# Issue order of probability transposes, attention value products and output-projection terms in the two-layer attention and retention trunk

A Trainium2 kernel in Tile, reviewed for correctness before it was run.

## The reference

~~~python
import jax, jax.numpy as jnp
from jax import lax
import numpy as np
D_MODEL = 1024
BATCH = 1
SEQ = 2048
DEPTH = 2
CHUNK = 64
MIX_WIDTH = D_MODEL
ATT_HEADS = 8
ATT_HEAD_DIM = 64
ATT_WIDTH = ATT_HEADS * ATT_HEAD_DIM
LEFT_CHUNKS = 8
BAND = (LEFT_CHUNKS + 1) * CHUNK
REL_CLIP = 256
RET_HEADS = 4
RET_HEAD_DIM = 128
RET_WIDTH = RET_HEADS * RET_HEAD_DIM
SPLIT_WIDTHS = (ATT_WIDTH, ATT_WIDTH, ATT_WIDTH, ATT_WIDTH,
                RET_WIDTH, RET_WIDTH, RET_WIDTH, RET_WIDTH)
IN_WIDTH = sum(SPLIT_WIDTHS)
EPS = 1e-6
ROPE_BASE = 10000.0
NEG_INF = -1e30
kernel_name = "hybrid_chunked_attn_retention"
def rms_norm(x, gain=None):
    xf = x.astype(jnp.float32)
    y = xf * lax.rsqrt(jnp.mean(xf * xf, axis=-1, keepdims=True) + EPS)
    if gain is not None:
        y = y * gain.astype(jnp.float32)
    return y.astype(x.dtype)
def rotary_tables(positions, dim):
    inv_freq = 1.0 / (ROPE_BASE ** jnp.linspace(0.0, 1.0, dim // 2, dtype=jnp.float32))
    ang = positions.astype(jnp.float32)[:, None] * inv_freq[None, :]
    return jnp.cos(ang), jnp.sin(ang)
def apply_rotary(t, cos, sin):
    t1, t2 = jnp.split(t, 2, axis=-1)
    c = cos[None, :, None, :]
    s = sin[None, :, None, :]
    return jnp.concatenate([t1 * c - t2 * s, t1 * s + t2 * c], axis=-1)
def chunked_rel_attention(q, k, v, rel_bias):
    b, s, h, dh = q.shape
    nc = s // CHUNK
    qc = q.astype(jnp.float32).reshape(b, nc, CHUNK, h, dh)
    pad = ((0, 0), (LEFT_CHUNKS * CHUNK, 0), (0, 0), (0, 0))
    kp = jnp.pad(k.astype(jnp.float32), pad).reshape(b, nc + LEFT_CHUNKS, CHUNK, h, dh)
    vp = jnp.pad(v.astype(jnp.float32), pad).reshape(b, nc + LEFT_CHUNKS, CHUNK, h, dh)
    kb = jnp.concatenate([kp[:, j:j + nc] for j in range(LEFT_CHUNKS + 1)], axis=2)
    vb = jnp.concatenate([vp[:, j:j + nc] for j in range(LEFT_CHUNKS + 1)], axis=2)
    scores = jnp.einsum("bnqhd,bnkhd->bnhqk", qc, kb) * (dh ** -0.5)
    q_off = jnp.arange(CHUNK)[:, None] + LEFT_CHUNKS * CHUNK
    k_off = jnp.arange(BAND)[None, :]
    dist = q_off - k_off
    bias = rel_bias.astype(jnp.float32)[:, jnp.clip(dist, -REL_CLIP, REL_CLIP) + REL_CLIP]
    key_pos = (jnp.arange(nc)[:, None] - LEFT_CHUNKS) * CHUNK + k_off
    valid = (key_pos >= 0)[None, :, None, None, :]
    scores = jnp.where(valid, scores + bias[None, None], NEG_INF)
    p = jax.nn.softmax(scores, axis=-1)
    out = jnp.einsum("bnhqk,bnkhd->bnqhd", p, vb)
    return out.reshape(b, s, h * dh)
def chunkwise_retention(q, k, v, cos, sin):
    b, s, h, dk = q.shape
    dv = v.shape[-1]
    nc = s // CHUNK
    q = apply_rotary(q.astype(jnp.float32), cos, sin)
    k = apply_rotary(k.astype(jnp.float32), cos, sin) * (dk ** -0.5)
    v = v.astype(jnp.float32)
    log_g = jnp.log1p(-jnp.exp2(-5.0 - jnp.arange(h, dtype=jnp.float32)))
    idx = jnp.arange(CHUNK, dtype=jnp.float32)
    intra_decay = jnp.exp(jnp.abs(idx[:, None] - idx[None, :])[None] * log_g[:, None, None])
    k_decay = jnp.exp((CHUNK - 1 - idx)[None, :] * log_g[:, None])
    q_decay = jnp.exp((idx + 1.0)[None, :] * log_g[:, None])
    chunk_decay = jnp.exp(CHUNK * log_g)
    qc = q.reshape(b, nc, CHUNK, h, dk)
    kc = k.reshape(b, nc, CHUNK, h, dk)
    vc = v.reshape(b, nc, CHUNK, h, dv)
    att = jnp.einsum("bnihd,bnjhd->bnhij", qc, kc) * intra_decay[None, None]
    o_intra = jnp.einsum("bnhij,bnjhe->bnihe", att, vc)
    kv = jnp.einsum("bnjhd,hj,bnjhe->bnhde", kc, k_decay, vc)
    def step(state, kv_n):
        return state * chunk_decay[None, :, None, None] + kv_n, state
    _, states = lax.scan(step, jnp.zeros((b, h, dk, dv), jnp.float32), jnp.moveaxis(kv, 1, 0))
    states = jnp.moveaxis(states, 0, 1)
    o_inter = jnp.einsum("bnihd,hi,bnhde->bnihe", qc, q_decay, states)
    o = rms_norm(o_intra + o_inter)
    return o.reshape(b, s, h * dv)
def hybrid_layer(x, norm_gain, w_in, w_out, rel_bias, cos, sin):
    b, s, _ = x.shape
    hn = rms_norm(x, norm_gain)
    proj = hn @ w_in.astype(hn.dtype)
    cuts = list(np.cumsum(SPLIT_WIDTHS)[:-1])
    aq, ak, av, ag, rq, rk, rv, rg = jnp.split(proj, cuts, axis=-1)
    ya = chunked_rel_attention(aq.reshape(b, s, ATT_HEADS, ATT_HEAD_DIM),
                               ak.reshape(b, s, ATT_HEADS, ATT_HEAD_DIM),
                               av.reshape(b, s, ATT_HEADS, ATT_HEAD_DIM), rel_bias)
    yr = chunkwise_retention(rq.reshape(b, s, RET_HEADS, RET_HEAD_DIM),
                             rk.reshape(b, s, RET_HEADS, RET_HEAD_DIM),
                             rv.reshape(b, s, RET_HEADS, RET_HEAD_DIM), cos, sin)
    y = jnp.concatenate([ya * jax.nn.silu(ag.astype(jnp.float32)),
                         yr * jax.nn.silu(rg.astype(jnp.float32))], axis=-1).astype(x.dtype)
    return x + y @ w_out.astype(x.dtype)
def setup_inputs(seed: int = 0) -> dict:
    key = jax.random.key(seed)
    kx, kg, ki, ko, kb, kf = jax.random.split(key, 6)
    x = jax.random.normal(kx, (BATCH, SEQ, D_MODEL), jnp.float32)
    positions = jnp.arange(SEQ, dtype=jnp.int32)
    norm_gain = 1.0 + 0.02 * jax.random.normal(kg, (DEPTH, D_MODEL), jnp.float32)
    w_in = jax.random.normal(ki, (DEPTH, D_MODEL, IN_WIDTH), jnp.float32) * D_MODEL ** -0.5
    w_out = jax.random.normal(ko, (DEPTH, MIX_WIDTH, D_MODEL), jnp.float32) * MIX_WIDTH ** -0.5
    rel_bias = 0.1 * jax.random.normal(kb, (DEPTH, ATT_HEADS, 2 * REL_CLIP + 1), jnp.float32)
    final_gain = 1.0 + 0.02 * jax.random.normal(kf, (D_MODEL,), jnp.float32)
    return {"x": x, "positions": positions, "norm_gain": norm_gain, "w_in": w_in,
            "w_out": w_out, "rel_bias": rel_bias, "final_gain": final_gain}
def reference(x, positions, norm_gain, w_in, w_out, rel_bias, final_gain):
    cos, sin = rotary_tables(positions, RET_HEAD_DIM)
    for layer in range(DEPTH):
        x = hybrid_layer(x, norm_gain[layer], w_in[layer], w_out[layer], rel_bias[layer], cos, sin)
    return rms_norm(x, final_gain)
_drawn_inputs = setup_inputs
def setup_inputs(seed=0):
    import zlib
    import numpy as np
    out = dict(_drawn_inputs(seed))
    spreads = {}
    factors = {'rel_bias': 8.0, 'final_gain': 2.703}
    for name, (base, spread) in spreads.items():
        noise = np.random.default_rng([zlib.crc32(name.encode()), seed]).standard_normal(out[name].shape)
        drawn = base * np.exp(spread * noise) if base else spread * noise
        out[name] = __import__('jax').numpy.asarray(drawn.astype(out[name].dtype))
    for name, factor in factors.items():
        out[name] = (out[name] * factor).astype(out[name].dtype)
    return out
~~~

## The kernel before

This version passed the check below.

Parts that the change does not touch are left out, as marked.

~~~python
from contextlib import ExitStack
import concourse.bass as bass
import concourse.tile as tile
from concourse import mybir
from concourse.masks import make_identity
from concourse._compat import with_exitstack
F16 = mybir.dt.float16
BF16 = mybir.dt.bfloat16
F32 = mybir.dt.float32
I32 = mybir.dt.int32
AF = mybir.ActivationFunctionType
ALU = mybir.AluOpType
AX = mybir.AxisListType
PSUM = bass.MemoryType.PSUM
DRAM = bass.MemoryType.DRAM
P = 128
EPS = 1e-6
HALF_PI = 1.5707963267948966
RELW = 767
NEG = -1e20
LN_PSC = 10 * 0.6931471805599453
@with_exitstack
def hybrid_trunk(ctx: ExitStack, tc: tile.TileContext, x, pos, gain, gcol, w_in, w_out, rel, fgain,
                 invf, dmask, dcol, out):
    nc = tc.nc
    SEQ, D = x.shape
    DEPTH = w_in.shape[0]
    KT = D // P
    NT = SEQ // P
    NS = SEQ // 512
    NSW = 4
    act, dve, pool, pe, sp = nc.scalar, nc.vector, nc.gpsimd, nc.tensor, nc.sync
    E = mybir.EngineType
    ctx.enter_context(tc.manual_schedule(engines={E.PE, E.Activation, E.DVE, E.Pool}))
    cp = ctx.enter_context(tc.tile_pool(name="cp", bufs=1))
    b1 = ctx.enter_context(tc.tile_pool(name="b1", bufs=1))
    b2 = ctx.enter_context(tc.tile_pool(name="b2", bufs=2))
    b3 = ctx.enter_context(tc.tile_pool(name="b3", bufs=3))
    hp = ctx.enter_context(tc.tile_pool(name="hp", bufs=NS))
    w4 = ctx.enter_context(tc.tile_pool(name="w4", bufs=3))
    gp = ctx.enter_context(tc.tile_pool(name="gp", bufs=5))
    dp = ctx.enter_context(tc.tile_pool(name="dp", bufs=1, space=DRAM))
    psD = ctx.enter_context(tc.tile_pool(name="psD", bufs=2, space=PSUM))
    psS = ctx.enter_context(tc.tile_pool(name="psS", bufs=1, space=PSUM))
    psR = ctx.enter_context(tc.tile_pool(name="psR", bufs=4, space=PSUM))
    quarter = cp.tile([P, 1], F32, tag="warm", name="quarter")
    pool.memset(quarter, HALF_PI)
    rdc = cp.tile([P, 4], F32, tag="rdc", name="rdc")
    act.activation(rdc[:, 0:1], quarter, AF.Sin)
    ones = cp.tile([P, 1], BF16, tag="ones", name="ones")
    pool.memset(ones, 1.0)
    ident = cp.tile([P, P], F32, tag="ident", name="ident")
    make_identity(nc, ident)
    mhalf = cp.tile([P, 1], F32, tag="mhalf", name="mhalf")
    pool.memset(mhalf, -0.5)
    invf_sb = cp.tile([P, 1], F32, tag="invf", name="invf_sb")
    gsb = cp.tile([P, DEPTH * KT], F32, tag="gsb", name="gsb")
    dcs = cp.tile([P, 12], F32, tag="dcs", name="dcs")
    y_d = [dp.tile([P, D], F32, tag=f"y_d{t}", name=f"y_d{t}") for t in range(NT)]
    x_d = [dp.tile([P, D], F32, tag=f"x_d{t}", name=f"x_d{t}") for t in range(NT)]
    tab_d = [dp.tile([2, P, 512], F32, tag=f"tab{n}", name=f"tab{n}") for n in range(NS)]
    TWO_PI = 6.283185307179586
    P1 = TWO_PI * 4096.0
    PA, PB, PC, PD = 25600.0, 134.0, 1.921875, 84.0 / 16384.0
    PE_ = P1 - PA - PB - PC - PD
    QA = 6.28125
    QB = round((TWO_PI - QA) * 2.0 ** 21) / 2.0 ** 21
    QC = TWO_PI - QA - QB
    MAGIC = 12582912.0
    PI_CL = 3.14159250259399414
    def tables(ns, wk):
# ... lines 72 to 111 left out
        if len(ns) > 1:
            later(7, lambda: store(1, ns[1]))
        yield
    TAB_STEPS = 18
    class St:
        pass
    def norm_scale(sq, nm, ig=None, k=14):
        e = b2.tile([P, 1], I32, tag="p2e", name=f"e{nm}")
        s = b2.tile([P, 1], I32, tag="p2s", name=f"s{nm}", bufs=8)
        i = b2.tile([P, 1], I32, tag="p2i", name=f"i{nm}", bufs=12)
        dve.tensor_scalar(e, sq.bitcast(I32), 24, 23, op0=ALU.logical_shift_right, op1=ALU.logical_shift_left)
        dve.tensor_scalar(s, e, -1.0, float((190 + k) << 23), op0=ALU.mult, op1=ALU.add)
        dve.tensor_scalar(i, e, float((64 - k) << 23), None, op0=ALU.add)
        if ig is not None:
            dve.tensor_scalar(i.bitcast(F32), i.bitcast(F32), ig[:, 0:1], None, op0=ALU.mult)
        return s.bitcast(F32), i.bitcast(F32)
    gains = {}
    def gain_load(l):
        g = gains.setdefault(l, St())
        g.b = cp.tile([P, D], F32, tag="gb", name=f"gb{l}")
        in_turn(sp.dma_start(g.b, gain[l:l + 1, :].to_broadcast([P, D])))
    def gain_spread():
        b = gains[0].b
        for h in range(2):
            ps = psR.tile([P, 512], F32, tag="small", name=f"gb{h}")
# ... lines 137 to 139 left out
    def gain_scale(l):
        g = gains.setdefault(l, St())
        small = lambda tag, w=1, t=F32: b2.tile([P, w], t, tag=tag, name=f"{tag}{l}", bufs=1)
# ... lines 143 to 149 left out
        g.i = b2.tile([P, 1], F32, tag="gi", name=f"gi{l}")
# ... lines 151 to 162 left out
        g.m = b2.tile([P, 1], F32, tag="gm", name=f"gm{l}")
        g.e = b2.tile([P, 1], F32, tag="ge", name=f"ge{l}")
        g.s = b2.tile([P, 1], I32, tag="gv", name=f"gv{l}", bufs=1)
# ... lines 166 to 171 left out
    def mul_cols(tag, a, b, c, nm, bufs=3):
        t_ = b2.tile([P, 1], F32, tag=tag, name=f"{tag}{nm}", bufs=bufs)
        act.activation(t_, a, AF.Copy, scale=c)
        if b is not None:
            act.activation(t_, t_, AF.Copy, scale=b[:, 0:1])
        return t_
    hT = {}
    ring = {}
    def squares(xt, nm, junk):
        ss = b2.tile([P, 1], F32, tag="ss", name=f"ss{nm}", bufs=4)
        act.activation(junk, xt, AF.Square, accum_out=ss)
        return ss
    def rms_of(ss, m, e, nm):
        dve.tensor_scalar(ss, ss, m, e, op0=ALU.mult, op1=ALU.add)
        rs = b2.tile([P, 1], F32, tag="rs", name=f"rs{nm}", bufs=4)
        pool.tensor_tensor(rs, ss, mhalf, op=ALU.pow)
        return rs
    def hT_of(l, n):
        if (l, n) not in hT:
            hT[l, n] = (hp.tile([P, KT, 512], F16, tag="hTh", name=f"hTh{l}_{n}"),
                        hp.tile([P, KT, 512], F16, tag="hTl", name=f"hTl{l}_{n}"))
        return hT[l, n]
    def row_pair(nm):
        return (b2.tile([P, 1280], F16, tag="sc", name=f"rh{nm}")[:, 0:D],
                b2.tile([P, 1280], F16, tag="pq", name=f"rl{nm}")[:, 0:D])
    def rows_hi(rows, xt, s_=None):
        act.activation(rows[0], xt, AF.Copy, scale=1.0 if s_ is None else s_[:, 0:1])
    def rows_lo(rows, xt, s_=None):
        if s_ is None:
            dve.tensor_tensor(rows[1], xt, rows[0], op=ALU.subtract)
        else:
            dve.scalar_tensor_tensor(out=rows[1], in0=xt, scalar=s_[:, 0:1], in1=rows[0], op0=ALU.mult, op1=ALU.subtract)
    def transpose_rows(rows, dh, dl, turn=False):
        for d, r in ((dh, rows[0]), (dl, rows[1])):
            i = sp.dma_start_transpose(out=d, in_=r)
            if turn:
                in_turn(i)
    class Tok:
# ... lines 210 to 212 left out
        def sq(self):
            self.ss = b2.tile([P, 1], F32, tag="ss", name=f"ss{self.nm}", bufs=4)
# ... lines 215 to 221 left out
        def tr(self):
            self.pt = []
            for h in range(2):
                pt = psR.tile([P, KT // 2, P], F32, tag="small", name=f"pt{self.nm}_{h}")
                for kt in range(KT // 2):
                    c = (h * KT // 2 + kt) * P
                    pe.transpose(pt[:, kt, :], self.x[:, c:c + P], ident)
                self.pt.append(pt)
        def hi(self):
# ... lines 231 to 247 left out
    TSEC = (0, 1, 4, 5)
    VSEC = (2, 6, 3, 7)
    def load_sec(src, nm, halves=False, turn=False):
        v = src.rearrange("(k p) c -> p k c", p=P)
        if not halves:
            st = w4.tile([P, KT, P], F32, tag="w4", name=f"st{nm}")
            i = sp.dma_start(st, v)
            if turn:
                in_turn(i)
            return [(st, 0, KT)]
        h = KT // 2
        st = [b2.tile([P, 3 - i, 512], F16, tag=("rot2", "rot3")[i], name=f"st{nm}_{i}") for i in range(2)]
# ... lines 260 to 264 left out
    def sumsq(sts, nm, dst):
        m1 = b2.tile([P, len(sts)], F32, tag="m1", name=f"m1{nm}", bufs=4)
# ... lines 267 to 271 left out
    def lowp(m1, nm):
        mb = b2.tile([P, 1], BF16, tag="mb", name=f"mb{nm}", bufs=4)
        dve.tensor_copy(mb, m1)
        return mb
    def allsum(mb, nm, lo=2.0 ** -60, ps=None):
        if ps is None:
            ps = psR.tile([P, 512], F32, tag="small", name=f"ms{nm}")
        pe.matmul(ps[:, 0:1], ones.to_broadcast([P, P]), mb, start=True, stop=True)
        m2 = b2.tile([P, 1], F32, tag="m2", name=f"m2{nm}")
# ... lines 281 to 293 left out
    def T_units(g, iv, nm, j):
        if j == 1:
            g.c = mul_cols("c", iv[0], iv[1], 2.0 ** 9, nm)
            g.nc = mul_cols("nc", g.c, None, -1.0, nm)
            g.ci = b2.tile([P, 1], F32, tag="ci", name=f"ci{nm}", bufs=3)
# ... lines 299 to 302 left out
    class Sections:
        def __init__(self, l, s, g, halves=False):
            g.msk = b2.tile([P, P], F32, tag="msk", name=f"msk{l}_{s}")
# ... lines 306 to 311 left out
            g.h = b3.tile([P, 4, KT, P], F16, tag="wh", name=f"wh{self.nm}")
            g.l = b3.tile([P, 4, KT, P], F16, tag="wl", name=f"wl{self.nm}")
# ... lines 314 to 364 left out
    def prep_V(l, s, g):
        nm = f"V{l}_{s}"
        g.vh = b3.tile([P, KT, 512], F16, tag="wh", name=f"wh{nm}")
        g.vl = b3.tile([P, KT, 512], F16, tag="wl", name=f"wl{nm}")
        c0 = s * P
        sts = []
        def ld(j):
            o = VSEC[j] * 512 + c0
            sts.append(load_sec(w_in[l, :, o:o + P], f"{nm}{j}", turn=j == 2))
        def sq(j):
            return sumsq(sts[j], f"{nm}{j}", g.vh[:, :, j * P:(j + 1) * P])
# ... lines 376 to 381 left out
        ld(1)
        later(5, lambda: ld(2))
        yield
        iv = [None] * 3
# ... lines 386 to 411 left out
    def prep_Omax(l, go, j0, j1):
        nm = f"O{l}"
        if j0 == 0:
            go.mm = b2.tile([P, KT], F32, tag="omax", name=f"omax{nm}")
# ... lines 416 to 428 left out
        m1 = b2.tile([P, 1], F32, tag="m1", name=f"m1{nm}", bufs=4)
# ... lines 430 to 435 left out
        go.os = b2.tile([P, 1], F32, tag="o_s", name=f"o_s{l}")
        go.oi = b2.tile([P, 1], F32, tag="o_i", name=f"o_i{l}")
# ... lines 438 to 440 left out
    def prep_O(l, g, go):
        nm = f"O{l}_0"
        g.vh = b3.tile([P, KT, 512], F16, tag="wh", name=f"wh{nm}")
        g.vl = b3.tile([P, KT, 512], F16, tag="wl", name=f"wl{nm}")
# ... lines 445 to 452 left out
    NH = 4 * 2 * DEPTH
    rel_d = dp.tile([NH, RELW + 1], F32, tag="rel_d", name="rel_d")
    def rel_reverse():
        c8 = (RELW + 1) // P
        rl = b2.tile([P, D], F32, tag="q", name="rl")
        rt = b1.tile([P, c8, NH], F32, tag="dT", name="rt")
        anti = b1.tile([P, KT, P], F16, tag="ktok", name="anti").rearrange("p k c -> p (k c)").bitcast(F32)[:, 0:P]
# ... lines 460 to 465 left out
        ps = psR.tile([P, c8, NH], F32, tag="small", name="rlt")
# ... lines 467 to 470 left out
        for hf in range(2):
            pr = psR.tile([P, c8 // 2, P], F32, tag="small", name=f"rlr{hf}")
# ... lines 473 to 478 left out
    def bias_scratch(l, s):
        for hh in range(2):
            h = 2 * s + hh
            d = dp.tile([P * RELW], F32, tag=f"toep{h % 4}", name=f"toep{l}_{h}")
# ... lines 483 to 488 left out
    def bias_tiles(l, s, g):
        g.bias = []
        for hh in range(2):
            h = 2 * s + hh
            bt = b3.tile([P, 640], F32, tag="bias", name=f"bias{l}_{h}")
# ... lines 494 to 503 left out
    def in_turn(i):
        if not ring.get("free"):
            return
        tc.keep_in_program_order(i)
    def flow(k=0):
        if len(pipe) > k:
            pipe.pop(0)()
    deferred = []
    def later(k, fn):
        deferred.append([k, fn])
    def tick():
# ... lines 515 to 522 left out
    def in_order(apart, terms):
        return [(kt, w) for w in terms for kt in range(KT)] if apart else [(kt, w) for kt in range(KT) for w in terms]
    def dense_T(l, s, n, g, st):
        hh, hl = hT[l, n]
        nm = f"{l}_{s}_{n}"
        st.tabc = b1.tile([P, 512], F32, tag="tabc", name=f"tabc{nm}")
        st.tabs = b1.tile([P, 512], F32, tag="tabs", name=f"tabs{nm}")
        def tab_load():
            while n not in tab_done:
                assert bg
                pull(1)
            in_turn(sp.dma_start(st.tabc, tab_d[n][0]))
            in_turn(sp.dma_start(st.tabs, tab_d[n][1]))
        first = (l, s, n) == (0, 0, 0)
        def soon(fn):
            if first:
                fn()
            else:
                later(1, fn)
        def evacuate(j, ps):
            if j == 0:
                st.q = b2.tile([P, 2, 2, 512], F16, tag="q", name=f"q{nm}")
                qq = b1.tile([P, 2, 512], F16, tag="qq", name=f"qq{nm}")
# ... lines 546 to 555 left out
            elif j == 1:
                st.k = b3.tile([P, 2, 512], F16, tag="k", name=f"k{nm}")
                kk = b1.tile([P, 2, 512], F16, tag="swp", name=f"kk{nm}")
# ... lines 559 to 567 left out
            else:
                w = 5 - j
                rot = b2.tile([P, w, 512], F16, tag=f"rot{j}", name=f"rot{nm}_{j}")
                if j == 2:
                    raw = rot[:, 1:3].rearrange("p a c -> p (a c)").bitcast(F32)
                else:
                    raw = b1.tile([P, 512], F32, tag="qq", name=f"raw{nm}")
                act.activation(raw, ps, AF.Copy, scale=2.0 ** -16)
                def swap(rot=rot, raw=raw, j=j):
                    swp = b1.tile([P, 512], F32, tag="swp", name=f"swp{nm}_{j}")
                    sp.dma_start(swp[0:64, :], raw[64:128, :])
                    sp.dma_start(swp[64:128, :], raw[0:64, :])
                    def turn():
                        pool.tensor_tensor(raw, raw, st.tabc, op=ALU.mult)
                        pool.tensor_tensor(swp, swp, st.tabs, op=ALU.mult)
# ... lines 583 to 589 left out
                    def tokens():
                        st.kt = b1.tile([P, KT, P], F16, tag="ktok", name=f"kt{nm}")
                        sp.dma_start_transpose(out=st.kt, in_=rot.rearrange("p a c -> p (a c)"))
                    if not first:
                        plan = {3: turn, 6: upper, 7: lower, **({9: third} if j == 2 else {10: tokens})}
                    elif j == 2:
                        plan = {4: turn, 11: upper, 12: lower, 13: third}
                    else:
                        plan = {3: turn, 5: upper, 6: lower, 7: tokens}
                    for k_, fn in plan.items():
                        later(k_, fn)
                if j == 2:
                    st.rq = rot
                    swap()
                    if first:
                        later(1, tab_load)
                else:
                    st.rk = rot
                    later(9 if first else 3, swap)
        if first:
            ps, terms = {}, ((g.h, hh), (g.h, hl), (g.l, hh))
            def part(j, a, w):
                if j not in ps:
                    p_, tag = (psD, "dense") if j < 2 else (psR, "small")
                    ps[j] = p_.tile([P, 512], F32, tag=tag, name=f"dT{nm}_{j}")
# ... lines 615 to 617 left out
                w_, h_ = terms[w]
                for kt in range(KT):
                    pe.matmul(ps[j][:, cs], w_[:, j, kt, :], h_[:, kt, cs], start=(k0 == 0 and kt == 0),
                              stop=(k0 == 2 and kt == KT - 1))
            st.terms = {}
            st.part, st.evacuate = part, lambda j: evacuate(j, ps[j])
            yield
            return
        for j in range(4):
            if j == 2:
                tab_load()
            ps = psD.tile([P, 512], F32, tag="dense", name=f"dT{nm}_{j}")
# ... lines 630 to 632 left out
            m = 0
            for kt, (w_, h_) in in_order(j == 0, ((g.h, hh), (g.l, hh), (g.h, hl))):
                pe.matmul(ps, w_[:, j, kt, :], h_[:, kt, :], start=(m == 0), stop=(m == 23))
                m += 1
                if m in (8, 16):
# ... lines 638 to 640 left out
    def dense_V(l, s, n, g, st):
        hh, hl = hT[l, n]
        nm = f"{l}_{s}_{n}"
        st.v = b3.tile([P, 4, 2, 129], F16, tag="v", name=f"v{nm}")
# ... lines 645 to 649 left out
        for a in range(4):
            ps = psD.tile([P, 512], F32, tag="dense", name=f"dV{nm}_{a}")
            m = 0
            for kt, (w_, h_) in in_order(a == 0, ((g.vh, hh), (g.vh, hl), (g.vl, hh))):
                pe.matmul(ps, h_[:, kt, a * P:(a + 1) * P], w_[:, kt, :], start=(m == 0), stop=(m == 23))
                m += 1
                if m in (8, 16):
                    yield
            rv = gp.tile([P, 3, P], F16, tag="rv", name=f"rv{nm}_{a}")
            gt = gp.tile([P, 256], F32, tag="gt", name=f"gt{nm}_{a}")
# ... lines 660 to 665 left out
            def rests(a=a, ps=ps, pv_=pv_, vh_=vh_, rv=rv, gt=gt):
# ... lines 667 to 670 left out
                dve.scalar_tensor_tensor(out=gt, in0=gt, scalar=1.0, in1=ps[:, 256:512], op0=ALU.add, op1=ALU.mult)
            later(1, rests)
            st.rv.append(rv)
            st.g.append(gt)
            yield
    def attention(l, s, n, g, st, prev):
# ... lines 677 to 681 left out
        def qk(a, hx):
            u = St()
            u.a, u.hx = a, hx
            u.nm = f"{l}_{s}_{n}_{a}_{hx}"
            u.nb = nb = min(5, 4 * n + a + 1)
            u.w = w = nb * P
            u.kts = [(st if t // 4 == n else prev, t % 4) for t in range(4 * n + a + 1 - nb, 4 * n + a + 1)]
            S = psS.tile([P, 1024], F32, tag="S", name=f"S{u.nm}")
            cs = slice(a * P, (a + 1) * P)
            cuts = sorted({0, nb} | {j for j in range(nb) if u.kts[j] == (st, 0) or j == 4})
            for j0, j1 in zip(cuts, cuts[1:]):
                q_, a_ = u.kts[j0]
                k_ = q_.k[:, hx, a_ * P:(a_ + j1 - j0) * P]
                o = S[:, j0 * P:j1 * P]
                pe.matmul(o, st.q[:, hx, 0, cs], k_, start=True, stop=False)
                pe.matmul(o, st.q[:, hx, 1, cs], k_, start=False, stop=True)
            v = b2.tile([P, 640], F32, tag="sc", name=f"sc{u.nm}")[:, 0:w]
            m = b2.tile([P, 1], F32, tag="mq", name=f"mq{u.nm}")
            dve.tensor_tensor_reduce(out=v, in0=S[:, 0:w], in1=g.bias[hx][:, 640 - w:640], scale=1.0, scalar=-3.0e38,
                                     op0=ALU.add, op1=ALU.max, accum_out=m)
            dve.tensor_scalar(m, m, g.nc[:, 0:1], LN_PSC, op0=ALU.mult, op1=ALU.add)
            act.activation(v, v, AF.Exp, bias=m[:, 0:1], scale=g.c[:, 0:1])
            pq = b2.tile([P, 1280], F16, tag="pq", name=f"pq{u.nm}")
            act.activation(pq[:, 0:w], v, AF.Copy)
            pool.tensor_tensor(pq[:, w:2 * w], v, pq[:, 0:w], op=ALU.subtract)
            u.p = b2.tile([P, 10, P], F16, tag="pT", name=f"pT{u.nm}")[:, 0:2 * nb, :]
            later(1, lambda: sp.dma_start_transpose(out=u.p, in_=pq[:, 0:2 * w]))
            return u
        def pv(u):
            t = 4 * n + u.a
            if u.hx == 0:
                ya[u.a] = psR.tile([P, 2, 256], F32, tag="small", name=f"o{u.nm}")
            o = ya[u.a]
            for b, (q_, a_) in enumerate(u.kts):
                v_ = q_.v[:, a_, u.hx, :]
                pe.matmul(o[:, u.hx, 0:129], u.p[:, b, :], v_, start=(b == 0), stop=False)
                pe.matmul(o[:, u.hx, 0:65], u.p[:, u.nb + b, :], v_[:, 0:65], start=False, stop=(b == u.nb - 1))
            if u.hx == 0:
                return
            y = b2.tile([P, 2, 64], F32, tag="ya", name=f"ya{u.nm}")
            rl = b2.tile([P, 2, 1], F32, tag="rl", name=f"rl{u.nm}")
            def out_():
                w = o[:, :, 192:256]
                dve.reciprocal(rl, o[:, :, 64:65])
                dve.tensor_copy(y, o[:, :, 65:129])
                dve.tensor_tensor(w, y, o[:, :, 0:64], op=ALU.add)
                dve.scalar_tensor_tensor(out=w, in0=w, scalar=g.ka[:, 0:1], in1=rl.to_broadcast([P, 2, 64]), op0=ALU.mult,
                                         op1=ALU.mult)
                dve.tensor_tensor(y, w, st.g[u.a][:, 0:P].rearrange("p (h d) -> p h d", h=2), op=ALU.mult)
                yf = y.rearrange("p h d -> p (h d)")
                later(1, lambda: in_turn(sp.dma_start(y_d[t][:, s * P:(s + 1) * P], yf)))
            later(1, out_)
        ret = retention(l, s, n, g, st)
        rounds_ret = (5, 10, 10, 14, 14, 18, 18, 23) if (l, s, n) == (0, 0, 0) else [6 * a + b for a in range(4) for b in (0, 5)]
        for i, (a, hx) in enumerate(units):
            flow(1)
            u = qk(a, hx)
            for r in range(3 * i, 3 * i + 3):
                for _ in range(rounds_ret.count(r)):
                    next(ret, None)
                if r % 3 == 2:
                    pipe.append(lambda u=u: pv(u))
                yield
    def products(out_, pairs):
        for i, (w_, m_) in enumerate(pairs):
            pe.matmul(out_, w_, m_, start=(i == 0), stop=(i + 1 == len(pairs)))
    def upper_of(dst, src):
        act.activation(dst[:, 0], src, AF.Copy, scale=2.0 ** -11)
    def rest_of(dst, src):
        dve.scalar_tensor_tensor(out=dst[:, 1], in0=dst[:, 0], scalar=-2.0 ** 11, in1=src, op0=ALU.mult, op1=ALU.add)
    def retention(l, s, n, g, st):
        for a in range(4):
            t = 4 * n + a
            nm = f"{l}_{s}_{t}"
            cs = slice(a * P, (a + 1) * P)
            last = t == NT - 1
            r1 = psR.tile([P, 512], F32, tag="small", name=f"r1{nm}")
            products(r1[:, 0:P], [(st.rk[:, i, cs], st.rq[:, j, cs]) for i, j in ((0, 0), (0, 1), (1, 0))])
            dT = b1.tile([P, 2, P], F16, tag="dT", name=f"dT{nm}")
            later(1, lambda r1=r1: dve.tensor_tensor(r1[:, P:2 * P], r1[:, 0:P], g.msk, op=ALU.mult))
            later(2, lambda dT=dT, r1=r1: upper_of(dT, r1[:, P:2 * P]))
            later(3, lambda dT=dT, r1=r1: rest_of(dT, r1[:, P:2 * P]))
            yield
            r2 = psR.tile([P, 512], F32, tag="small", name=f"r2{nm}")
# ... lines 766 to 771 left out
            if not last:
                kh, kl = st.kt[:, a, :], st.kt[:, 4 + a, :]
                products(r2[:, P:2 * P], [(kh, rv[:, 0]), (kh, rv[:, 1]), (kl, rv[:, 0])])
                if t == 0:
                    ring["state"] = b1.tile([P, P], F32, tag="state", name=f"state{nm}")
                ns = ring["state"]
                sh = ring["halves"] = b1.tile([P, 2, P], F16, tag="sh", name=f"sh{nm}")
                def add(r2=r2, ns=ns, t=t):
# ... lines 780 to 782 left out
                    else:
                        dve.tensor_scalar(ns, r2[:, P:2 * P], 2.0 ** (-7 - s), None, op0=ALU.mult)
                later(1, add)
                later(2, lambda sh=sh, ns=ns: upper_of(sh, ns))
                later(3, lambda sh=sh, ns=ns: rest_of(sh, ns))
                later(4, lambda ns=ns: act.activation(ns, ns, AF.Copy, scale=(1.0 - 2.0 ** (-5 - s)) ** P))
            ss = b2.tile([P, 1], F32, tag="rss", name=f"rss{nm}")
            def fin(t=t, a=a, r2=r2, ss=ss, nm=nm):
                y = b1.tile([P, P], F32, tag="yr", name=f"yr{nm}")
                dve.scalar_tensor_tensor(out=y, in0=r2[:, 0:P], scalar=ss[:, 0:1], in1=st.g[a][:, P:256],
                                         op0=ALU.mult, op1=ALU.mult)
                later(1, lambda: in_turn(sp.dma_start(y_d[t][:, 512 + s * P:512 + (s + 1) * P], y)))
            def root(ss=ss, fin=fin):
                dve.tensor_scalar(ss, ss, g.ra[:, 0:1], g.re[:, 0:1], op0=ALU.mult, op1=ALU.add)
                pool.tensor_tensor(ss, ss, mhalf, op=ALU.pow)
                later(2, fin)
            later(1, lambda r2=r2, ss=ss: act.activation(r2[:, 2 * P:3 * P], r2[:, 0:P], AF.Square,
                                                         accum_out=ss))
            later(2, root)
            yield
    def y_load(l, t):
# ... lines 804 to 806 left out
        if t < 8:
            u.y = w4.tile([P, D], F32, tag="w4", name=f"yy{u.nm}")
        else:
            u.y = b2.tile([P, D], F32, tag="q", name=f"yy{u.nm}")
# ... lines 811 to 814 left out
    def x_load(l, u):
# ... lines 816 to 818 left out
        else:
            u.x = w4.tile([P, D], F32, tag="w4", name=f"xx{u.nm}")
# ... lines 821 to 823 left out
    def y_squares(l, u):
        u.m = b2.tile([P, 1], F32, tag="ym", name=f"ym{u.nm}")
# ... lines 826 to 831 left out
    def y_scale(u, go):
        dve.tensor_scalar(u.m, u.m, 2.0 ** -100, None, op0=ALU.max)
        u.sy, iy = norm_scale(u.m, u.nm)
        u.sc = b2.tile([P, 1], F32, tag="osc", name=f"osc{u.nm}", bufs=4)
        dve.tensor_scalar(u.sc, iy, go.oi[:, 0:1], None, op0=ALU.mult)
    def y_turn(u, end=False):
        if u.t + 1 == NT:
            u.h, u.lo = (b2.tile([P, 10, P], F16, tag="pT", name=f"y{c}{u.nm}")[:, 0:KT, :] for c in "hl")
        else:
            u.h = b1.tile([P, KT, P], F16, tag=("tabc", "qq")[u.t % 2], name=f"yh{u.nm}")
            u.lo = b1.tile([P, KT, P], F16, tag=("tabs", "swp")[u.t % 2], name=f"yl{u.nm}")
        transpose_rows(u.rows, u.h, u.lo, end and u.t == 1)
    def final(t, xt, at):
        def sq():
            return squares(xt, f"f{t}", psS.tile([P, D], F32, tag="S", name=f"fj{t}"))
# ... lines 847 to 853 left out
    def residual(l, t, xt, rows):
# ... lines 855 to 861 left out
        def mul():
            u.x = xt if rows else psS.tile([P, D], F32, tag="S", name=f"xn{nm}")
# ... lines 864 to 872 left out
    def final_part(t, xt, c):
        cols = (slice(0, 512), slice(512, 896), slice(896, 1024))[c]
        part = xt[:, cols]
        junk = psS.tile([P, D], F32, tag="S", name=f"fj{t}_{c}")[:, 0:cols.stop - cols.start]
        ss = b2.tile([P, 1], F32, tag="ss", name=f"ssf{t}_{c}", bufs=4)
# ... lines 878 to 888 left out
        rs = b2.tile([P, 1], F32, tag="rs", name=f"rsf{t}", bufs=4)
# ... lines 890 to 895 left out
    def wout(l, go, gc, us, wT=None):
        end = l + 1 == DEPTH
        halves = [(t, c) for t in range(NT) for c in range(2)]
        if not end:
            halves[-3], halves[-2] = halves[-2], halves[-3]
        events = {}
        for r in range(6 * NT):
            T, i = divmod(r, 6)
            t, c = halves[r // 3]
            u = us[t]
            if ring["att_done"] and i % 3 == 1:
                flow()
            for fn in events.pop(r, ()):
                fn()
            if end:
                if i == 0 and 0 < T < NT - 1:
                    rows_lo(us[T + 1].rows, us[T + 1].y, us[T + 1].sy)
                if i == 1 and T + 1 < NT:
                    y_turn(us[T + 1], True)
                if r == 0 or (i == 3 and T + 3 < NT):
                    us.append(y_load(l, T + 3 if r else 2))
                if i == (3 if T == 0 else 1) and T + 1 < NT:
                    x_load(l, us[T + 1])
                if T + 2 < NT:
# ... lines 920 to 926 left out
            if r // 3 == 2 * NT - 1 and end:
                for m in range(16 * (i % 3), 16 * (i % 3) + 16):
                    kt, w = divmod(m % 24, 3)
                    q = m // 24
                    c0, cn = ((0, 384), (384, 128))[q]
                    h_, w_ = ((u.h, gc[c].vh), (u.h, gc[c].vl), (u.lo, gc[c].vh))[w]
                    if m % 24 == 0:
                        ps = psD.tile([P, 512], F32, tag="dense", name=f"dO{l}_{t}_{c}_{q}")
                    pe.matmul(ps[:, 0:cn], h_[:, kt, :], w_[:, kt, c0:c0 + cn], start=(m % 24 == 0), stop=(m % 24 == 23))
                    if m % 24 == 23:
                        xs = u.x[:, 512 + c0:512 + c0 + cn]
                        dve.scalar_tensor_tensor(out=xs, in0=ps[:, 0:cn], scalar=u.sc[:, 0:1], in1=xs, op0=ALU.mult,
                                                 op1=ALU.add)
                        final_part(t, u.x, 1 + q)
                yield
                continue
            if i % 3 == 0:
                ps = psD.tile([P, 512], F32, tag="dense", name=f"dO{l}_{t}_{c}")
            for m in range(8 * (i % 3), 8 * (i % 3) + 8):
                kt, w = divmod(m, 3)
                h_, w_ = ((u.h, gc[c].vh), (u.h, gc[c].vl), (u.lo, gc[c].vh))[w]
                pe.matmul(ps, h_[:, kt, :], w_[:, kt, :], start=(m == 0), stop=(m == 23))
            if i % 3 == 2:
                xs = u.x[:, c * 512:(c + 1) * 512]
                keep(dve.scalar_tensor_tensor(out=xs, in0=ps, scalar=u.sc[:, 0:1], in1=xs, op0=ALU.mult, op1=ALU.add))
                if end and t + 1 == NT:
                    final_part(t, u.x, 0)
                if c == 1:
                    if not end:
                        sp.dma_start(x_d[t], u.x)
                        rows = [w_[:, 2 + t % 2].rearrange("p k c -> p (k c)") for w_ in (wT.g.h, wT.g.l)]
                        residual(l + 1, t, u.x, rows if t < 4 else None)
                    elif t + 1 < NT:
                        final(t, u.x, lambda k, fn, r=r: events.setdefault(r + k, []).append(fn))
            yield
        yield
# ... lines 963 to 979 left out
    def grp(l, s):
        if (l, s) not in groups:
            groups[l, s] = Grp()
        return groups[l, s]
    def run(gen, att, thirds):
        left = thirds
        for _ in gen:
            tick()
            before, behind = next(ring["listed"], ("", ""))
            do(before)
            if att[0] is not None and next(att[0], att) is att:
                att[0] = None
            ring["att_done"] = att[0] is None
            do(behind)
            todo = sum(max(b[1], 0) for b in bg)
            if todo == 0 and bg:
                todo = 1
            if bg:
                pull(min(-(-todo // max(left, 1)), todo))
            left -= 1
    def norm_steps(ts, spaces, rows):
        def load(u, k):
            u.x = spaces[k] if spaces else w4.tile([P, D], F32, tag="w4", name=f"xin{u.t}")
            if not spaces:
                sp.dma_start(u.x, x[u.t * P:(u.t + 1) * P, :])
        def sq(u, k):
# ... lines 1006 to 1023 left out
    def weight_steps():
# ... lines 1025 to 1031 left out
        def v_init():
            g.vh = b3.tile([P, KT, 512], F16, tag="wh", name=f"wh{nm}")
            g.vl = b3.tile([P, KT, 512], F16, tag="wl", name=f"wl{nm}")
# ... lines 1035 to 1062 left out
    def layer_steps(l, go, gO, us):
# ... lines 1064 to 1067 left out
        def oload(j):
            o = gO[1]
            if j == 0:
                o.vh = b3.tile([P, KT, 512], F16, tag="wh", name=f"wh{no}")
                o.vl = b3.tile([P, KT, 512], F16, tag="wl", name=f"wl{no}")
# ... lines 1073 to 1081 left out
        def vload(j):
# ... lines 1083 to 1085 left out
            else:
                st = b2.tile([P, KT, P], F32, tag="q", name=f"st{nm}{j}")
                sp.dma_start(st, src.rearrange("(k p) c -> p k c", p=P))
                sts.append([(st, 0, KT)])
        def vsq(j):
            if j == 0:
                g.vh = b3.tile([P, KT, 512], F16, tag="wh", name=f"wh{nm}")
                g.vl = b3.tile([P, KT, 512], F16, tag="wl", name=f"wl{nm}")
# ... lines 1094 to 1105 left out
        def units():
            if not vu_:
                vu_.append(V_units(l + 1, 0, g, iv, nm))
            next(vu_[0])
# ... lines 1110 to 1125 left out
    xa = b3.tile([P, 2, D], F32, tag="wh", name="xa")
    xb = b3.tile([P, 2, D], F32, tag="wl", name="xb")
# ... lines 1128 to 1136 left out
    class Scales:
        used = 0
        def __init__(self, nm, w):
            self.nm, self.w = nm, w
            self.m = b2.tile([P, 2], F32, tag="qm", name=f"m1{nm}", bufs=5)[:, 0:w]
        def sq(self, k, src, dst):
            act.activation(dst, src, AF.Square, accum_out=self.m[:, k:k + 1])
        def lp(self):
            self.mb = b2.tile([P, 2], BF16, tag="qb", name=f"mb{self.nm}")[:, 0:self.w]
            dve.tensor_copy(self.mb, self.m)
        def sc(self):
# ... lines 1148 to 1151 left out
            if w == 2 and nm == "V2":
                ps_, w = b2.tile([P, 1], F32, tag="m2", name=f"m2s{nm}"), 1
                dve.tensor_reduce(ps_, ps, axis=AX.X, op=ALU.add)
                ps = ps_
            m2, e, s_, i_ = (b2.tile([P, 2], (F32, I32, I32, I32)[i], tag=f"q{i}", name=f"sc{i}{nm}",
# ... lines 1157 to 1167 left out
    W = Sections(0, 0, g00, False)
    gains[0] = St()
    t0 = tables((0,), [gp.tile([P, 256], F32, tag="gt", name=f"wk{i}") for i in range(4)])
# ... lines 1171 to 1178 left out
    def gain_row():
        gains[0].b = cp.tile([P, D], F32, tag="gb", name="gb0")
# ... lines 1181 to 1193 left out
    ms0 = psS.tile([P, D], F32, tag="S", name="ms0")
# ... lines 1195 to 1197 left out
    g00.vh = b3.tile([P, KT, 512], F16, tag="wh", name="whV0_0")
    g00.vl = b3.tile([P, KT, 512], F16, tag="wl", name="wlV0_0")
# ... lines 1200 to 1228 left out
    def V_un():
        if not vu:
            vu.append(V_units(0, 0, g00, scs["V0"].i + scs["V2"].i, "V0_0"))
        next(vu[0])
# ... lines 1233 to 1278 left out
    LAYER = [("yl0", "yl1"), ("ys1 xl0", ""), ("", ""), ("ys0", "yc0 yh0"), ("", ""), ("yc1", ""), ("", "yo0"),
# ... lines 1280 to 1304 left out
    LAST = [("", "yl0 xl0 yl1"), ("", "ys0"), ("", ""), ("", "yc0"), ("", "yh0"), ("", "yo0 ys1"), ("", "yc1"),
# ... lines 1306 to 1309 left out
    for l in range(DEPTH):
        gO = [Grp(), Grp()]
        go = Grp()
        for s in range(NSW):
            g = grp(l, s)
            for n in range(NS):
                first = (l, s, n) == (0, 0, 0)
                if not first:
                    st = St()
                    states[l, s, n] = st
                    dT = dense_T(l, s, n, g, st)
                else:
                    st = st0
                if n == 0 and not first:
                    bs, bt = bias_scratch(l, s), bias_tiles(l, s, g)
                    later(3, lambda bs=bs: next(bs))
                    for k in (7, 11, 17, 21):
                        later(k, lambda bt=bt: next(bt))
                if (l, s) == (0, 0) and 0 < n < NS - 1:
                    pairs = [xs0[0], w4.tile([P, D], F32, tag="w4", name="rows8") if n == 1 else xs0[1]]
# ... lines 1330 to 1334 left out
                if (l, s, n) == (0, 1, 2):
                    for l_ in range(1, DEPTH):
                        gr = gain_scale(l_)
                        later(2, lambda gr=gr: next(gr))
                        later(10, lambda gr=gr: next(gr))
                        later(18, lambda gr=gr: next(gr))
                if (l, s, n) == (0, 0, 2):
                    weight_steps()
                if n == 1 and (l, s) != (0, 0):
                    if s + 1 < NSW:
                        push(prep_T(l, s + 1, grp(l, s + 1)), 25)
                    else:
                        push(prep_O(l, gO[0], go), 9)
                if n == NS - 1 and s == 1 and l + 1 < DEPTH:
                    gain_load(l + 1)
                if n == 2 and 0 < s < 3:
                    push(prep_Omax(l, go, 4 * s - 4, 4 * s), 13 if s == 1 else 16)
                last = n == NS - 1 and s == NSW - 1
                if last:
                    us = []
                    sections = layer_steps(l, go, gO, us)
                    ring["listed"] = iter(LAYER if l + 1 < DEPTH else LAST)
                if not first:
                    run(dT, att, 12 if last else 10 if n == 0 else 18 if (l, s, n) == (0, 0, NS - 1) else 22 if (l, s) == (0, 0) else 24)
                if n == NS - 1 and (l, s) != (0, 0):
                    if s + 1 < NSW:
                        push(prep_V(l, s + 1, grp(l, s + 1)), 23)
                run(dense_V(l, s, n, g, st), att, 24 if n == NS - 1 and s < NSW - 1 else 12)
                if first:
                    sp_order.__exit__(None, None, None)
                    ring["free"] = True
                if att[0] is not None:
                    drain(att[0])
                att = [attention(l, s, n, g, st, states.get((l, s, n - 1)))]
        pull(1000)
        if l + 1 == DEPTH:
            ring["fg"] = b3.tile([P, D], F32, tag="wh", name="fg")
# ... lines 1372 to 1413 left out
def kernel(**inputs):
# ... lines 1415 to 1421 left out
    for name, a in arrays_of(inputs).items():
        arrays[f"in_{name}_dram"] = a
        args.append(nc.dram_tensor(f"in_{name}_dram", a.shape, _mybir.dt.from_np(a.dtype), kind="ExternalInput").ap())
    shape = arrays["in_x_dram"].shape
    args.append(nc.dram_tensor("out_0_dram", shape, _mybir.dt.from_np(_np.dtype("float32")), kind="ExternalOutput").ap())
# ... lines 1427 to 1431 left out
~~~

## The change

In the first section of layer 0, each attention unit but unit 0 now issues its score matmuls and any retention step of that round before the value product of the unit two places earlier. The tensor engine then has ready work while the transposed probabilities of that older unit are still arriving. The tile for the transposed probabilities is created next to the DMA that fills it. In the output projection, the first column half runs all high-by-high terms first and uses the low half of the transposed rows last, so that the later of the two transposes has more time to land.

~~~diff
--- before.py
+++ after.py
@@ -703,10 +703,12 @@
             act.activation(v, v, AF.Exp, bias=m[:, 0:1], scale=g.c[:, 0:1])
             pq = b2.tile([P, 1280], F16, tag="pq", name=f"pq{u.nm}")
             act.activation(pq[:, 0:w], v, AF.Copy)
             pool.tensor_tensor(pq[:, w:2 * w], v, pq[:, 0:w], op=ALU.subtract)
-            u.p = b2.tile([P, 10, P], F16, tag="pT", name=f"pT{u.nm}")[:, 0:2 * nb, :]
-            later(1, lambda: sp.dma_start_transpose(out=u.p, in_=pq[:, 0:2 * w]))
+            def turn():
+                u.p = b2.tile([P, 10, P], F16, tag="pT", name=f"pT{u.nm}")[:, 0:2 * nb, :]
+                sp.dma_start_transpose(out=u.p, in_=pq[:, 0:2 * w])
+            later(1, turn)
             return u
         def pv(u):
             t = 4 * n + u.a
             if u.hx == 0:
@@ -733,13 +735,17 @@
             later(1, out_)
         ret = retention(l, s, n, g, st)
         rounds_ret = (5, 10, 10, 14, 14, 18, 18, 23) if (l, s, n) == (0, 0, 0) else [6 * a + b for a in range(4) for b in (0, 5)]
         for i, (a, hx) in enumerate(units):
-            flow(1)
+            first = i and (l, s) == (0, 0)
+            if not first:
+                flow(1)
             u = qk(a, hx)
             for r in range(3 * i, 3 * i + 3):
                 for _ in range(rounds_ret.count(r)):
                     next(ret, None)
+                if first and r == 3 * i:
+                    flow(1)
                 if r % 3 == 2:
                     pipe.append(lambda u=u: pv(u))
                 yield
     def products(out_, pairs):
@@ -942,9 +948,9 @@
                 continue
             if i % 3 == 0:
                 ps = psD.tile([P, 512], F32, tag="dense", name=f"dO{l}_{t}_{c}")
             for m in range(8 * (i % 3), 8 * (i % 3) + 8):
-                kt, w = divmod(m, 3)
+                kt, w = divmod(m, 3) if c else (m % KT, m // KT)
                 h_, w_ = ((u.h, gc[c].vh), (u.h, gc[c].vl), (u.lo, gc[c].vh))[w]
                 pe.matmul(ps, h_[:, kt, :], w_[:, kt, :], start=(m == 0), stop=(m == 23))
             if i % 3 == 2:
                 xs = u.x[:, c * 512:(c + 1) * 512]
~~~

## The check

The check is the build for the chip, then a run in the instruction-level simulator with its race detector on. The run must end, and the outputs must be finite and agree with the reference within bounds. The ways it can end:

A. it passes
B. a data race: two accesses to the same memory (SBUF, PSUM or DRAM) that nothing orders, a PSUM bank conflict among them
C. a semaphore race: a wait that different increments can meet, or an increment or clear that is not ordered with a wait and can change what the wait sees
D. deadlock or hang: instructions wait on each other for ever, whether the build finds the cycle, the simulator stops, or the run times out
E. NaN or inf turns up in an output or on the way
F. wrong values: finite, but they differ from the reference by more than the check allows
G. a read of memory that was never written or still holds another tile's data, or an access out of bounds
H. the build refuses the kernel: no space, an operand or instruction that the hardware rules do not allow, or a check of the builder such as low-precision accumulation
I. the chip stops the program with an error

## The review, before the run

**`u.p` and the tag `pT` (two slots).** `turn` in `qk` now creates the tile and starts the transpose, one tick after `qk`.
- `turn` closes over `u`, `pq`, `w` and `nb`. All are locals of one `qk` call, so there is no late binding across units.
- `pv(u)` reads `u.p`. It is appended at `r % 3 == 2` and popped in a later step, several ticks after `turn`. The old version already needed the transpose to be traced before `pv`, and `pv` has only moved later.
- For slot reuse, `pv(i-2)` must be issued before the write of unit `i`. In section (0,0), `flow(1)` runs at `r == 3 * i` before that step's `yield`, and `turn` runs at the next tick. The order is therefore `qk(i)`, `pv(i-2)`, `turn(i)`, with units `i-1` and `i` live in two slots.
- Elsewhere, and at `i == 0`, `flow(1)` still precedes `qk`.

**Pipe depth.** With an empty pipe, units 0 and 1 pop nothing. Unit 2 pops unit 0 and leaves one entry, and the append makes two. Across sections, unit 0 pops the previous u6 and unit 1 pops u7. These are the same steps as before. The v tiles they read (three buffers) are not replaced until a later `dense_V`.

**PSUM tag `small` (four slots), the place that deserves the least trust.** The tensor engine keeps program order. A first write could deadlock if all four slots held tiles whose last accessor comes later in program order.
- For n > 0 the retention rounds are 0, 5, 6, 11, 12, 17, 18, 23. The moved `flow(1)` meets a retention step at 6, 12 and 18. There the order changes from o, r1 to r1, o.
- For n = 0 the only meeting is round 18, where o, r2, r1 becomes r2, r1, o.
- Nothing in that step releases a `small` tile. `out_`, the mask multiply, `rest_of` and `fin` are all deferred to later ticks. The live count at the last allocation is the same in both orders.
- Worked case at round 6: r2(0) is live until tick 9, and r1(1) and o(0) join it, making three. Any background tiles add equally to both versions.

**PSUM tag `S` (one slot, two banks).** `qk(i)` waits for the `tensor_tensor_reduce` of unit `i-1`, issued earlier. `pv` does not touch S.

**Deferred order.** `out_` now follows `turn` in the list. `turn` neither allocates `small` PSUM nor writes what `out_` reads. The vector order (mask multiply, then `out_`) matches the new tensor order (r1, then `pv`). The `in_turn` stores of y may swap places, but each depends only on work already issued, so the chain is not likely to close.

**Output projection.** `(m % KT, m // KT)` with KT = 8 and m in 0..23 gives w in 0..2 and kt in 0..7, each pair once.
- `start=(m == 0)` and `stop=(m == 23)` still bound one group in one bank. As the Trainium skill's "PSUM — Partial Sum Buffer" says, only the first matmul should clear the accumulate bits; that holds here.
- The first third now reads every kt of `gc[0].vh`, where the old one reached only kt 2. `prep_O` fills that tile, is pushed at n = 1 of the last section, and is drained at latest by `pull(1000)`. The half still handled by `layer_steps` is `gO[1]`, where c = 1 keeps the old order.
- `u.h` is filled by one transpose DMA, so reading all of its kt early is no different from reading kt 0. `u.lo` is read later than before.
- The last read of `vl` moves one round earlier and that of `vh` stays in the third round, so reuse of `wh` and `wl` is not delayed.
- The special branch for the last half is untouched.

**Numerics.** The same 24 fp32 products are summed in another order, which changes only rounding.

**Shapes, space, names.** The tile shapes and slices are unchanged. `first` is local to `attention`, and `(l, s)` are its arguments.

Chances: A 0.90, B 0.01, C 0.01, D 0.04, E 0.005, F 0.01, G 0.015, H 0.01, I 0.00.

Forecast: A

## The result

The version passed the check. It also gave the right result on a Trainium2 chip.

## An earlier try

An earlier version of this change deadlocked:

~~~text
DeadlockException: Deadlock detected!
Tile msk0_2_3825 (needed by I-3826, InstDMACopy from kernel.py::315) is waiting for a slot of tag 'msk' of pool 'b2' (bufs=2); all of that tag's slots are held by msk0_0_154, msk0_1_1580.
Tile xin15_1847 (needed by I-1848, InstDMACopy from kernel.py::1006) is waiting for a slot of tag 'w4' of pool 'w4' (bufs=3); all of that tag's slots are held by xin12_1649, xin13_1666, xin14_1742.
Tile gt0_0_1_3_1555 (needed by I-1557, InstActivation from kernel.py::663) is waiting for a slot of tag 'gt' of pool 'gp' (bufs=5); all of that tag's slots are held by gt0_0_0_2_919, gt0_0_0_3_968, gt0_0_1_0_1302, gt0_0_1_1_1399, gt0_0_1_2_1488.
Tile dT0_0_2_1_1670 (needed by I-1671, InstMatmult from kernel.py::635) is waiting for a slot of tag 'dense' of pool 'psD' (bufs=2); all of that tag's slots are held by dT0_0_2_0_1586, dV0_0_1_3_1502.
If the tiles on a line above must be live at the same time, raise bufs= for their tag or give some of them another tag.
  line 1429, in kernel: with _tile.TileContext(nc) as tc:
~~~

From that version to this one:

~~~diff
--- before.py
+++ after.py
@@ -698,20 +698,22 @@
             v = b2.tile([P, 640], F32, tag="sc", name=f"sc{u.nm}")[:, 0:w]
             m = b2.tile([P, 1], F32, tag="mq", name=f"mq{u.nm}")
             dve.tensor_tensor_reduce(out=v, in0=S[:, 0:w], in1=g.bias[hx][:, 640 - w:640], scale=1.0, scalar=-3.0e38,
                                      op0=ALU.add, op1=ALU.max, accum_out=m)
             dve.tensor_scalar(m, m, g.nc[:, 0:1], LN_PSC, op0=ALU.mult, op1=ALU.add)
             act.activation(v, v, AF.Exp, bias=m[:, 0:1], scale=g.c[:, 0:1])
             pq = b2.tile([P, 1280], F16, tag="pq", name=f"pq{u.nm}")
             act.activation(pq[:, 0:w], v, AF.Copy)
             pool.tensor_tensor(pq[:, w:2 * w], v, pq[:, 0:w], op=ALU.subtract)
-            u.p = b2.tile([P, 10, P], F16, tag="pT", name=f"pT{u.nm}")[:, 0:2 * nb, :]
-            later(1, lambda: sp.dma_start_transpose(out=u.p, in_=pq[:, 0:2 * w]))
+            def turn():
+                u.p = b2.tile([P, 10, P], F16, tag="pT", name=f"pT{u.nm}")[:, 0:2 * nb, :]
+                sp.dma_start_transpose(out=u.p, in_=pq[:, 0:2 * w])
+            later(1, turn)
             return u
         def pv(u):
             t = 4 * n + u.a
             if u.hx == 0:
                 ya[u.a] = psR.tile([P, 2, 256], F32, tag="small", name=f"o{u.nm}")
             o = ya[u.a]
             for b, (q_, a_) in enumerate(u.kts):
                 v_ = q_.v[:, a_, u.hx, :]
                 pe.matmul(o[:, u.hx, 0:129], u.p[:, b, :], v_, start=(b == 0), stop=False)
@@ -728,25 +730,27 @@
                 dve.scalar_tensor_tensor(out=w, in0=w, scalar=g.ka[:, 0:1], in1=rl.to_broadcast([P, 2, 64]), op0=ALU.mult,
                                          op1=ALU.mult)
                 dve.tensor_tensor(y, w, st.g[u.a][:, 0:P].rearrange("p (h d) -> p h d", h=2), op=ALU.mult)
                 yf = y.rearrange("p h d -> p (h d)")
                 later(1, lambda: in_turn(sp.dma_start(y_d[t][:, s * P:(s + 1) * P], yf)))
             later(1, out_)
         ret = retention(l, s, n, g, st)
         rounds_ret = (5, 10, 10, 14, 14, 18, 18, 23) if (l, s, n) == (0, 0, 0) else [6 * a + b for a in range(4) for b in (0, 5)]
         for i, (a, hx) in enumerate(units):
-            if i == 0:
+            first = i and (l, s) == (0, 0)
+            if not first:
                 flow(1)
             u = qk(a, hx)
-            flow(2)
             for r in range(3 * i, 3 * i + 3):
                 for _ in range(rounds_ret.count(r)):
                     next(ret, None)
+                if first and r == 3 * i:
+                    flow(1)
                 if r % 3 == 2:
                     pipe.append(lambda u=u: pv(u))
                 yield
     def products(out_, pairs):
         for i, (w_, m_) in enumerate(pairs):
             pe.matmul(out_, w_, m_, start=(i == 0), stop=(i + 1 == len(pairs)))
     def upper_of(dst, src):
         act.activation(dst[:, 0], src, AF.Copy, scale=2.0 ** -11)
     def rest_of(dst, src):
@@ -939,19 +943,19 @@
                         xs = u.x[:, 512 + c0:512 + c0 + cn]
                         dve.scalar_tensor_tensor(out=xs, in0=ps[:, 0:cn], scalar=u.sc[:, 0:1], in1=xs, op0=ALU.mult,
                                                  op1=ALU.add)
                         final_part(t, u.x, 1 + q)
                 yield
                 continue
             if i % 3 == 0:
                 ps = psD.tile([P, 512], F32, tag="dense", name=f"dO{l}_{t}_{c}")
             for m in range(8 * (i % 3), 8 * (i % 3) + 8):
-                kt, w = divmod(m, 3)
+                kt, w = divmod(m, 3) if c else (m % KT, m // KT)
                 h_, w_ = ((u.h, gc[c].vh), (u.h, gc[c].vl), (u.lo, gc[c].vh))[w]
                 pe.matmul(ps, h_[:, kt, :], w_[:, kt, :], start=(m == 0), stop=(m == 23))
             if i % 3 == 2:
                 xs = u.x[:, c * 512:(c + 1) * 512]
                 keep(dve.scalar_tensor_tensor(out=xs, in0=ps, scalar=u.sc[:, 0:1], in1=xs, op0=ALU.mult, op1=ALU.add))
                 if end and t + 1 == NT:
                     final_part(t, u.x, 0)
                 if c == 1:
                     if not end:
~~~

## Which parts matter

Each of these was run through the same check:

- the change without its part at lines 707 to 708 (from `u.p = b2.tile([P, 10, P], F16, tag="pT", name=f"pT{u.nm}")[:, 0:2 * nb`) of the kernel before: passed the check
- the change without its part at lines 737 to 737 (from `flow(1)`) of the kernel before: passed the check
- the change without its part at lines 742 to 742 (from `if r % 3 == 2:`) of the kernel before: deadlocked ("DeadlockException: Deadlock detected! / Tile msk0_2_3459 (needed by I-3460, InstDMACopy from kernel.py::315) is waiting for a slot of tag 'msk' of pool 'b2' (bufs=2); all of that tag's slots are held by msk0_0_154, msk0_1_1543. / Tile pT0_0_0_1_0_1143 (needed by I-1144, InstDmaTransposeAnt from kernel.py::709) is waiting for a slot of tag 'pT' of pool 'b2' (bufs=2); all of that tag's slots are held by pT0_0_0_0_0_1019, pT0_0_0_0_1_1081.")

## Why

**How far the value products lag.** `flow(k)` pops one entry when `len(pipe) > k`.
- In section (0,0), starting empty, units 0 and 1 pop nothing.
- At unit 2 the moved `flow(1)` pops only if two entries are queued. Unit 0 was appended at r = 2 and unit 1 at r = 5, so two are queued and `pv(0)` runs.
- From then on, unit i pops `pv(i-2)`. The attention step that holds it is the same as before the change; for every unit but 0 it now follows `qk(i)` and any retention step of that round.

**`pT`, two slots.** Within the step the order is `qk(i)`, `pv(i-2)`, then `turn` at a later tick through `later(1, turn)`. The readers of unit i-2's tile are therefore issued before the transpose that needs its slot.

This order is not shown to be needed: the earlier try issued `pv(i-2)` after `turn(i)`, on `sp`, which is not among the `manual_schedule` engines, and its message names no `pT` tile. The run without the part at line 742 goes much further. There, units 1 to 7 of section (0,0) pop nothing. `pT0_0_0_1_0` waits, and the slots are held by `pT0_0_0_0_0` and `pT0_0_0_0_1`. The holders are written earlier in the code, but their value products come only in later attention calls, after the waiter. The quoted message does not show the links between the two.

**`gt`, five slots.** The earlier try is decisive here. It used `flow(2)` after `qk`, so unit i popped `pv(i-3)` and three entries were left at the end of an attention call. With units in (a, hx) order, as the `pT` names suggest, those are units 5, 6 and 7.
- Unit 5 is (2, 1), and its `out_` is the last attention reader of `gt0_0_0_2`. It was then issued only in the attention of n = 1, which is created after `dense_V` of n = 1.
- The waiter, `gt0_0_1_3` in `dense_V` of n = 1, comes earlier in the code than that `out_`.
- The vector engine meets `rests` of `gt0_0_1_3` before that `out_`. `rests` needs the scalar engine's write, the write needs the slot, and the slot needs `out_`. That closes the cycle, assuming `drain` only exhausts the generator (its body is left out).
- The blocked `dT0_0_2_1` fits: one of its holders, `dV0_0_1_3`, is read by that same blocked `rests`.

In the passing version, unit 7 pops `pv(5)` inside the attention of n = 0. If `dense_T` and `dense_V` yield twelve times each, that is the first yield of `dense_V` for a = 3, so `out_` is issued just before `gt0_0_1_3` is written. One more unit of lag loses this margin.

**The tile's place.** The run without the part at lines 707 to 708 passed. A slot is given at the first write, which is the transpose in both forms.

**The run without the part at line 737.** It passed, but it does not test two flows per unit. With no local assignment, `first` resolves to the trunk loop's `first`. That is false by the time the attention of (0,0,0) is stepped, so the old order is what ran.

**Output projection.** `(m % KT, m // KT)` visits the same 24 pairs once. `start=(m == 0)` and `stop=(m == 23)` still bound the group, so only rounding can move. A wrong modulus would repeat or skip terms. The version without this part was not run; the earlier try shows nothing about it, because it deadlocked in layer 0, before any output projection.

No timing is shown, so whether the reorder helps is open.

## On a chip

The version also gave the right result on a Trainium2 chip, so that point is closed for this run. One hazard that gives only wrong data, transposing DMAs in flight together from two descriptor streams ("DMA: Bandwidth & Descriptors" in the Trainium skill), is not raised by the printed code: every DMA transpose shown is issued from `sp`. Nothing shown says what other inputs or timings would give.

## The review in hindsight

The forecast was right. The deciding step was the pipe count ("Unit 2 pops unit 0 and leaves one entry, and the append makes two"). The message of the run without the part at line 742 lists a waiting `pT` tile, beside an `msk` tile.

One real flaw is where the review put its least trust. It chose the PSUM tag `small`, yet neither deadlock message names a `small` tile. It never counted `gt`, which has `bufs=5` against four tiles per `dense_V`. `out_` reads `st.g[u.a]`, so the lag of the value products helps decide when a `gt` slot comes back. The message of the earlier try lists that tag.

The conclusion survives because the change keeps each pop in the same attention step as before. The review stated that ("These are the same steps as before") but did not apply it to `gt`.

## What to carry to other kernels

When a change moves a consumer later in a software pipeline, count the new lag in units. Then check every tile whose release waits on that consumer or on its deferred follow-ups, even if it has other readers, not just the tile it reads first. Here a lag of two units passed, and a lag of three jammed the five-slot `gt` tag. Dropping the moved pop deadlocked with a tile of the two-slot `pT` tag waiting. Moving a `tile()` call next to its first write, by contrast, made no difference to whether the build passed.
